# A change to a kernel

A Trainium2 kernel in raw Bass. Each change is traced through the code before it is run; then its result is given, and at the end why.

## The inputs

From the reference program:

~~~python
D_MODEL = 1024
BATCH = 1
SEQ = 256
DEPTH = 2
GRID_W = 64
CTX_LEN = 256
N_MIXERS = 3
Q_BLOCK = 128
ROPE_THETA = 10000.0
NORM_EPS = 1e-6
N_MOD = 6
MLA_HEADS = 8
MLA_Q_LORA = 512
MLA_KV_LORA = 256
MLA_NOPE = 128
MLA_ROPE = 64
MLA_V = 128
CONV_WIDTH = 3
CONV_DIM = D_MODEL
GQA_HEADS = 16
GQA_KV_HEADS = 8
GQA_HEAD_DIM = 128
MOE_GROUPS = 4
MOE_EXPERTS_PER_GROUP = 8
MOE_EXPERTS = MOE_GROUPS * MOE_EXPERTS_PER_GROUP
MOE_TOP_K = 2
MOE_FF = 512
MOE_BLOCK = 128
N_A_LAYERS = DEPTH // 2
N_B_LAYERS = DEPTH - N_A_LAYERS
RMS_EPS = 1e-6
GATED_NORM_EPS = 1e-5
SSM_EXPAND = 2
SSM_D_INNER = SSM_EXPAND * D_MODEL
SSM_HEAD_DIM = 64
SSM_N_HEADS = SSM_D_INNER // SSM_HEAD_DIM
SSM_N_GROUPS = 8
SSM_D_STATE = 128
SSM_CONV = 4
SSM_CHUNK = 128
SSM_CONV_DIM = SSM_D_INNER + 2 * SSM_N_GROUPS * SSM_D_STATE
SSM_IN_DIM = SSM_D_INNER + SSM_CONV_DIM + SSM_N_HEADS
ATT_PATTERNS = ((128, 1), (512, 4), (2048, 16))
ATT_N_GROUPS = len(ATT_PATTERNS)
ATT_HEAD_DIM = 128
def setup_inputs(seed=0):
    out = dict(first_inputs(seed))
    for name, value in second_inputs(seed + 1).items():
        if name != "x":
            out[name + "_2"] = value
    return out
def setup_inputs(seed=0):
    import zlib
    import numpy as np
    out = dict(_drawn_inputs(seed))
    spreads = {}
    factors = {'mla_g_q': 8.0,
     'mla_g_kv': 5.9,
     'a_norm_2': 3.796,
     'ssm_conv_b_2': 4.102,
     'ssm_d_2': 53.328,
     'ssm_norm_2': 5.718,
     'kv_norm_2': 8.0,
     'b_norm_2': 8.0,
     'ffn_norm_2': 5.367}
    for name, (base, spread) in spreads.items():
        noise = np.random.default_rng([zlib.crc32(name.encode()), seed]).standard_normal(out[name].shape)
        drawn = base * np.exp(spread * noise) if base else spread * noise
        out[name] = __import__('jax').numpy.asarray(drawn.astype(out[name].dtype))
    for name, factor in factors.items():
        out[name] = (out[name] * factor).astype(out[name].dtype)
    return out
~~~

## The kernel

This version passes the check below. Parts that the changes do not touch are left out, as marked.

~~~python
import itertools
from contextlib import ExitStack
import numpy as np
import concourse.bass as bass
from concourse import mybir
from concourse.alu_op_type import AluOpType as ALU
F32 = mybir.dt.float32
F32R = mybir.dt.float32r
I32 = mybir.dt.int32
U32 = mybir.dt.uint32
ACT = mybir.ActivationFunctionType
AX = mybir.AxisListType
P = 128
BANK = 512
SLOT = 4096
RING = 6
HALF = SLOT // 2
D = 1024
KD = D // P
# ... lines 20 to 23 left out
MLA_HEADS = 8
# ... lines 25 to 34 left out
EXPERTS = GROUPS * PER_GROUP
# ... lines 36 to 67 left out
    at, out = 0, {}
# ... lines 69 to 75 left out
    at, out = 0, {}
# ... lines 77 to 93 left out
def slots_behind(areas):
    last = {slot: max(n for n, area in areas.items() if area // 2 == slot) for slot in range(RING)}
    free = [slot for slot in range(RING) if max(last[slot], last[(slot + 2) % RING]) < 6 * EXPERTS - 2]
    return min(free, key=lambda slot: max(last[(slot + n) % RING] for n in range(2)))
# ... lines 98 to 100 left out
class Signal:
    def __init__(self, sem, step=1):
        self.sem, self.step, self.n, self.values, self.known = sem, step, 0, {}, False
    def up(self, *key):
        self.n += self.step
        if key:
            self.mark(*key)
        return self.sem, self.step
    def mark(self, *key):
        assert self.known or key not in self.values, key
        assert not self.known or self.values[key] == self.n, key
        self.values[key] = self.n
    def at(self, *key):
        return self.sem, self.values[key] if self.known else 1
    def now(self):
        return self.sem, self.n
    def restart(self):
        self.n, self.known = 0, True
class Gate:
    def __init__(self, engine):
        self.engine, self.passed = engine, {}
    def wait_ge(self, sem, value):
        if value > self.passed.get(sem, 0):
            self.passed[sem] = value
            self.engine.wait_ge(sem, value)
# ... lines 126 to 134 left out
class Arena:
    def __init__(self, tensor, size, rounded):
        self.tensor, self.size, self.at, self.rounded = tensor, size, 0, rounded
    def take_twins(self, *shape):
        at = self.at
        plain = self.take(*shape)
        self.at = at
# ... lines 142 to 160 left out
class Banks:
    def __init__(self, psum, first):
        self.psum, self.first, self.table = psum, first, {}
        self.restart()
    def restart(self):
        self.turn, self.held, self.emptied = 0, set(), [self.first] * len(self.psum)
    def next(self, signal, *key):
        while self.turn in self.held:
            self.turn = (self.turn + 1) % len(self.psum)
        b, self.turn = self.turn, (self.turn + 1) % len(self.psum)
        (before, name), self.emptied[b], self.table[key] = self.emptied[b], (signal, key), b
        return self.psum[b], before.at(*name)
# ... lines 173 to 176 left out
    def of(self, *key):
        return self.psum[self.table[key]]
class Ring:
    def __init__(self, k):
        self.k = k
        self.slots, self.rounded = zip(*[k.twins(f"ring_{i}", [P, SLOT]) for i in range(RING)])
        self.landed = [k.counted(f"ring_landed_{i}", 16) for i in range(RING)]
        self.half_landed = [k.counted(f"half_landed_{i}", 16) for i in range(AREAS)]
        self.spare = {}
        self.restart()
    def restart(self):
        self.number, self.half, self.freed = 0, 0, [None] * RING
# ... lines 189 to 204 left out
class Chunk:
    def __init__(self, k, name, *pieces, split=True, reader=None):
        self.k, self.ring, self.name, self.pieces, self.split, self.reader = k, k.ring, name, pieces, split, reader or k.pe
        self.size = max(first + int(np.prod(shape)) for shape, first, *_ in pieces)
        self.number = 0
    def fetch(self, e, w):
        ring = self.ring
        self.number = ring.number
        slot = self.number % RING
        ring.wait_for(w, ring.freed[slot])
        for n in range(2 if self.split else 1):
            self.before, ring.freed[ring.number % RING] = ring.freed[ring.number % RING], (self.reader, ("free", ring.number))
            ring.number += 1
        for shape, first, source, *part in self.pieces:
            view = shaped(ring.slots[slot][:, first:first + int(np.prod(shape))], shape)
            e.dma_start(part[0](view) if part else view, source).then_inc(*ring.landed[slot].up())
        ring.landed[slot].mark(self.name)
    def landed(self):
        return self.ring.landed[self.number % RING].at(self.name)
    def cut(self, tensors, n=0):
        return [shaped(tensors[(self.number + n) % RING][:, first:first + int(np.prod(shape))], shape)
                for shape, first, *_ in self.pieces]
    def raw(self):
        return self.cut(self.ring.slots)
# ... lines 229 to 232 left out
    def round_scalar(self, e, w):
        ring, n = self.ring, self.size
        w.wait_ge(*self.landed())
        ring.wait_for(w, self.before)
        e.activation(ring.rounded[(self.number + 1) % RING][:, 0:n].bitcast(F32R), ring.slots[self.number % RING][:, 0:n],
                     ACT.Copy).then_inc(*self.k.act.up("high", self.name))
# ... lines 239 to 244 left out
    def round_piece_scalar(self, e, w, q):
        ring, cols = self.ring, slice(q * self.size // 4, (q + 1) * self.size // 4)
        w.wait_ge(*self.landed())
        ring.wait_for(w, self.before)
        e.activation(ring.rounded[(self.number + 1) % RING][:, cols].bitcast(F32R), ring.slots[self.number % RING][:, cols],
                     ACT.Copy).then_inc(*self.k.act.up("high", self.name, q))
# ... lines 251 to 262 left out
class Held:
    def __init__(self, k, name, view, source, freed):
        self.k, self.name, self.number, self.view, self.source, self.freed = k, name, name, view, source, freed
        self.landing = k.counted("landed_" + "_".join(str(part) for part in name), 16)
    def fetch(self, e, w):
        self.freed(w)
        e.dma_start(self.view, self.source).then_inc(*self.landing.up("landed"))
    def landed(self):
        return self.landing.at("landed")
    def raw(self):
        return [self.view]
class Half:
    def __init__(self, k, name, n_k, source):
        self.k, self.ring, self.name, self.n_k, self.source, self.number = k, k.ring, name, n_k, source, 0
        self.first, self.area = name[-1] * n_k, None
    def view(self):
        return self.ring.half_of(self.area).rearrange("p (k n) -> p k n", k=self.n_k)
    def fetch(self, e, w):
        ring = self.ring
        self.number, ring.half = ring.half, ring.half + 1
        freed = ring.halves.get(self.area) or ring.free_of(self.area)
        ring.halves[self.area] = (self.k.pe, ("half free", self.number))
        ring.wait_for(w, freed)
        e.dma_start(self.view(), self.source).then_inc(*ring.half_landed[self.area].up(self.name))
    def landed(self):
        return self.ring.half_landed[self.area].at(self.name)
class Modulation:
    def __init__(self, k, layer, first, steps, row, buffers=None):
        self.k, self.layer, self.first, self.end, self.row, self.chunks = k, layer, first, first + steps, row, {}
        source = k.a["w_mod"][layer].rearrange("(k p) n -> p k n", p=P)
        for at in range(first, self.end):
            name, columns = ("w_mod", layer, at), source[:, :, at * 512:(at + 1) * 512]
            self.chunks[at] = (Held(k, name, buffers[at][0], columns, buffers[at][1]) if buffers
                               else Chunk(k, name, ((KD, 512), 0, columns), split=False))
    def fetch(self, e, w, at):
        self.chunks[at].fetch(e, w)
    def step_tensor(self, e, w, at, turn=True):
        k, chunk = self.k, self.chunks[at]
        bank, emptied = k.banks.next(k.act, "mod row", self.layer, at)
        w.wait_ge(*emptied)
        w.wait_ge(*chunk.landed())
        (weights,) = chunk.raw()
        for i in range(KD):
            j = i % 4
            end = e.matmul(bank[32 * j:32 * j + 32, :], k.silu_cond[:, i, :], weights[:, i, :], start=i < 4, stop=i >= KD - 4)
        end.then_inc(*k.pe.up("mod row", self.layer, at))
        k.pe.mark("free", chunk.number)
        if turn and at > self.first:
            self.turn_tensor(e, w, at - 1)
    def turn_tensor(self, e, w, at):
        k = self.k
        bank, emptied = k.banks.next(k.dve, "mod part", self.layer, at)
        w.wait_ge(*emptied)
        w.wait_ge(*k.act.at("mod row", self.layer, at))
        for t in range(4):
            end = k.turn(e, bank[:, t * P:(t + 1) * P], self.row(at)[:, t * P:(t + 1) * P])
        end.then_inc(*k.pe.up("mod turn", self.layer, at))
    def close_tensor(self, e, w):
        self.turn_tensor(e, w, self.end - 1)
    def step_scalar(self, e, w, at):
        k = self.k
        w.wait_ge(*k.pe.at("mod row", self.layer, at))
        if at - 2 >= self.first:
            w.wait_ge(*k.pe.at("mod turn", self.layer, at - 2))
        bank = k.banks.of("mod row", self.layer, at)
        e.activation(self.row(at), bank[:, :], ACT.Copy).then_inc(*k.act.up("mod row", self.layer, at))
    def step_vector(self, e, w, at):
        k, dve = self.k, self.k.dve
        parts = k.banks.of("mod part", self.layer, at)[:, :].rearrange("p (t j c) -> p t c j", t=4, j=4)[:, :, 0:2, :]
        w.wait_ge(*k.pe.at("mod turn", self.layer, at))
        e.tensor_reduce(k.mod[:, self.layer, 4 * at:4 * at + 4, :], parts, AX.X, ALU.add
                        ).then_inc(*dve.up("mod part", self.layer, at))
    def close_vector(self, e, w):
        k, dve = self.k, self.k.dve
        tiles = slice(4 * self.first, 4 * self.end)
        mod = k.mod[:, self.layer, :, :]
        w.wait_ge(*dve.now())
        e.tensor_tensor(mod[:, tiles, :], mod[:, tiles, :], along(k.col("b_mod")[:, self.layer, tiles], 2), ALU.add
                        ).then_inc(*dve.up("mod", self.layer, self.first))
        for which, (j, norm) in enumerate(((1, "norm_mix"), (4, "norm_ffn"))):
            if tiles.start <= j * KD and (j + 1) * KD <= tiles.stop:
                w.wait_ge(*dve.now())
                e.scalar_tensor_tensor(k.gain[:, self.layer, which, :, :], mod[:, j * KD:(j + 1) * KD, :], 1.0,
                                       along(k.col(norm)[:, self.layer, :], 2), ALU.add, ALU.mult
                                       ).then_inc(*dve.up("gain", self.layer, which))
# ... lines 348 to 401 stand in the diff
        self.at = 2 * (len(steps) - 1)
        assert cond.shape[2] == self.at + 32 and 2 * len(steps) <= 32
        self.chunks = [modulation_chunk(k, layer, at) for layer, at in steps]
    def fetch(self, e, w, n):
        self.chunks[n].fetch(e, w)
    def zero_gpsimd(self, e):
        e.memset(self.cond, 0.0).then_inc(*self.k.pool.up("packed zero"))
    def cond_scalar(self, e, w):
        k = self.k
        w.wait_ge(*k.pool.at("packed zero"))
        w.wait_ge(*k.act.at("silu cond"))
        e.activation(self.cond[:, :, self.at:self.at + 2], k.silu_cond[:, :, 0:2], ACT.Copy).then_inc(*k.act.up("packed cond"))
    def step_tensor(self, e, w, n):
        k, chunk = self.k, self.chunks[n]
        last = n == len(self.steps) - 1
        if n == 0:
# ... lines 418 to 420 left out
            w.wait_ge(*k.act.at("packed cond"))
        bank = k.banks.of("packed rows")
        w.wait_ge(*chunk.landed())
        (weights,) = chunk.raw()
# ... lines 425 to 428 left out
        end.then_inc(*k.pe.up("packed", n))
# ... lines 430 to 432 left out
    def rows_scalar(self, e, w):
        k = self.k
        w.wait_ge(*k.pe.at("packed", len(self.steps) - 1))
        e.activation(self.rows, k.banks.of("packed rows")[:, :], ACT.Copy).then_inc(*k.act.up("packed rows"))
    def turn_tensor(self, e, w):
        k = self.k
        bank, emptied = k.banks.next(k.dve, "packed turned")
        w.wait_ge(*emptied)
        w.wait_ge(*k.act.at("packed rows"))
        for t in range(4):
            end = k.turn(e, bank[:, t * P:(t + 1) * P], self.rows[:, t * P:(t + 1) * P])
        end.then_inc(*k.pe.up("packed turned"))
    def close_vector(self, e, w):
        k, dve = self.k, self.k.dve
        w.wait_ge(*k.pe.at("packed turned"))
        parts = k.banks.of("packed turned")[:, :].rearrange("p (t j s c) -> p s t j c", t=4, j=4, c=2)[:, :, :, :, 0]
        spans = []
        for layer in sorted({layer for layer, _ in self.steps}):
# ... lines 451 to 456 left out
        for layer, tiles in spans:
            mod = k.mod[:, layer, :, 0]
            w.wait_ge(*dve.now())
            e.tensor_tensor(mod[:, tiles], mod[:, tiles], k.col("b_mod")[:, layer, tiles], ALU.add
                            ).then_inc(*dve.up("mod", layer, 4 if layer == 0 else 0))
            for which, (j, norm) in enumerate(((1, "norm_mix"), (4, "norm_ffn"))):
                if tiles.start <= j * KD and (j + 1) * KD <= tiles.stop:
                    w.wait_ge(*dve.now())
                    e.scalar_tensor_tensor(k.gain[:, layer, which, :, 0], mod[:, j * KD:(j + 1) * KD], 1.0,
                                           k.col(norm)[:, layer, :], ALU.add, ALU.mult).then_inc(*dve.up("gain", layer, which))
class Squares:
    def __init__(self, k, name, T, buffers, scale=None):
        self.k, self.name, self.T, self.buffers, self.scale = k, name, T, buffers, scale
# ... lines 470 to 472 left out
    def square_scalar(self, e, w, n, value, ready):
        k = self.k
        w.wait_ge(*ready)
        if n >= len(self.buffers):
            w.wait_ge(*k.pe.at("sum", self.name, n - len(self.buffers)))
# ... lines 478 to 480 left out
        _, emptied = k.banks.next(k.act, "root", self.name)
        k.banks.hold("root", self.name)
        w.wait_ge(*emptied)
    def sum(self, e, n, final):
        buf = self.buffers[n % len(self.buffers)]
        return e.matmul(self.k.banks.of("root", self.name)[:, 0:self.T], self.k.mat(f"ones_{D}"), buf, start=n == 0, stop=final)
    def tile_tensor(self, e, w, n, final):
        k = self.k
        w.wait_ge(*k.act.at("square", self.name, n))
        self.sum(e, n, final).then_inc(*k.pe.up("sum", self.name, n))
# ... lines 491 to 495 left out
class PooledSquares(Squares):
    def __init__(self, k, name, T, buffers, total):
        super().__init__(k, name, T, buffers)
        self.total = total
        self.number, k.n_pooled = k.n_pooled, k.n_pooled + 1
    def square_scalar(self, e, w, n, value, ready):
        k = self.k
        if n == 0:
            e.activation(k.root_of_one[:, self.number:self.number + 1], k.mat("ones")[:, 0:1], ACT.Sqrt).then_inc(*k.act.up())
# ... lines 505 to 516 left out
    def tile_tensor(self, e, w, n, final):
        k = self.k
        if final:
# ... lines 520 to 523 left out
            e.matmul(bank, k.mat(f"ones_{D}"), self.buffers[n % 2], start=False, stop=True
                     ).then_inc(*k.pe.up("sums", self.name))
            k.banks.drop("root", self.name)
class Kernel:
    def __init__(self, nc, ctx, a):
# ... lines 529 to 533 left out
        self.psum = [ctx.enter_context(nc.psum_tensor(f"bank_{i}", [P, BANK], F32)) for i in range(8)]
        self.banks = Banks(self.psum, (self.constants, ("constants",)))
# ... lines 536 to 538 left out
        self.cols, self.rows = self.sb("cols", [P, ncol]), self.sb("rows", [P, nrow])
# ... lines 540 to 544 left out
        self.mod = self.sb("mod", [P, 2, N_MOD * KD, 2])
        self.gain = self.sb("gain", [P, 2, 2, KD, 2])
        self.silu_cond = self.sb("silu_cond", [P, KD, 32])
# ... lines 548 to 551 left out
    def counted(self, name, step=1):
        self.signals.append(Signal(self.ctx.enter_context(self.nc.semaphore(name)), step))
        return self.signals[-1]
    def sb(self, name, shape, dt=F32):
        return self.ctx.enter_context(self.nc.sbuf_tensor(name, shape, dt))
    def twins(self, name, shape):
        at = -(-self.nc.sbuf_base // 32) * 32
# ... lines 559 to 562 left out
    def col(self, name):
        at, shape = self.layout[name]
        return shaped(self.cols[:, at:at + int(np.prod(shape))], shape)
    def row(self, name):
        at, n = self.row_at[name]
        return self.rows[:, at:at + n]
    def mat(self, name):
        return self.mats_rounded[:, MATS.index(name), :]
# ... lines 571 to 577 left out
    def weights(self, name, source, n_k, first, n):
# ... lines 579 to 591 left out
        bank, emptied = self.banks.next(self.pe, "warm", name)
# ... lines 593 to 598 left out
    def turn(self, e, out, in_, rows=P):
        return e.transpose(out, in_, self.mats_rounded[0:rows, 0, 0:rows])
    def product3(self, e, w, out, weights, values, n_k, ready, tiles=None, weights_move=False, start=True, stop=True):
# ... lines 602 to 612 left out
    def linear3_tensor(self, e, w, chunk, tag, first, n, values, n_k, T, empties, tiles=None, after=None):
        pe, (high,), (low,) = self.pe, chunk.high(), chunk.low()
        for t in range(n):
# ... lines 616 to 620 left out
            if t == n - 1:
                ends[1].then_inc(*pe.up("free", chunk.number + 1))
# ... lines 623 to 626 left out
    def halved_linear3_tensor(self, e, w, chunk, tag, first, n, values, n_k, T, empties, tiles, after):
# ... lines 628 to 632 left out
        for half in range(2):
            for t, out in enumerate(outs):
# ... lines 635 to 642 left out
                if half:
                    if t == n - 1:
                        ends[1].then_inc(*pe.up("free", chunk.number + 1))
# ... lines 646 to 648 left out
    def first_linear3_tensor(self, e, w, chunk, outs, weights, values, n_k, tiles, pieces=False):
# ... lines 650 to 661 left out
        end.then_inc(*pe.up("free", chunk.number))
# ... lines 663 to 668 left out
    def first_tiles_tensor(self, e, w, chunk, tag, n, values, n_k, T, empties, tiles, pieces=False):
# ... lines 670 to 676 left out
    def mean_tensor(self, e, w, name, buf, n_k, T, width):
        bank, emptied = self.banks.next(self.act, "root", name)
# ... lines 679 to 682 left out
        end.then_inc(*self.pe.up("sums", name))
    def root_scalar(self, e, w, name, T, free=None, eps=NORM_EPS, out=None):
        if free:
            w.wait_ge(*free)
        w.wait_ge(*self.pe.at("sums", name))
# ... lines 688 to 697 left out
    def norm_parts_vector(self, e, w, tag, value, gain, high, low, chunk=None):
# ... lines 699 to 707 left out
    def norm_parts_scalar(self, e, w, tag, value, high, chunk=None):
        for k in range(KD):
            w.wait_ge(*self.dve.at(tag, "value", k))
            e.activation(high(k).bitcast(F32R), value(k), ACT.Copy).then_inc(*self.act.up(tag, "high", k))
# ... lines 712 to 715 left out
    def modulated_parts_vector(self, e, w, tag, layer, T, high, low, chunk=None):
# ... lines 717 to 731 left out
    def modulated_parts_scalar(self, e, w, tag, layer, T, high, chunk=None):
        for k in range(KD):
            for c in range(T // SEQ):
                cols = slice(c * SEQ, (c + 1) * SEQ)
                w.wait_ge(*self.dve.at(tag, "value", k, c))
                e.activation(high(k)[:, cols].bitcast(F32R), self.A[:, k, cols], ACT.Identity,
                             bias=self.mod[:, layer, k, c:c + 1]).then_inc(*self.act.up(tag, "high", k, c))
# ... lines 739 to 754 left out
class Start:
    def __init__(self, k):
        self.k = k
# ... lines 758 to 761 left out
    def scalar(self, e, w):
# ... lines 763 to 767 left out
        e.activation(k.mats_rounded[:, :, :].bitcast(F32R), k.mats_plain[:, :, :], ACT.Copy).then_inc(*k.act.up("mats rounded"))
        w.wait_ge(*k.pool.at("cond zero"))
        e.activation(k.silu_cond[:, :, 0:2], k.col("cond"), ACT.Silu).then_inc(*k.act.up("silu cond"))
    def tensor(self, e, w):
        w.wait_ge(*self.k.constants.at("constants"))
        w.wait_ge(*self.k.act.at("silu cond"))
    def vector(self, e, w):
        w.wait_ge(*self.k.constants.at("constants"))
    def gpsimd(self, e, w):
        k = self.k
        e.memset(k.silu_cond[:, :, :], 0.0).then_inc(*k.pool.up("cond zero"))
        w.wait_ge(*k.constants.at("constants"))
def k_flat(view):
    return view.rearrange("p a b -> p (a b)")
class Mla:
    def __init__(self, k):
# ... lines 784 to 787 left out
        ar.at = 0
        self.S = [[ar.take(BANK) for _ in range(2)] for _ in range(2)]
        (self.CKV, self.CKV_low), self.KPE = ar.take_twins(2, T), ar.take(2, T)
        (self.QN, self.O_high), self.QR = ar.take_twins(MLA_HEADS, SEQ), ar.take(MLA_HEADS // 2, SEQ)
        self.squared, self.CKV_high = ar.take_twins(2, T)
        self.V, V_rounded = ar.take_twins(4, MLA_HEADS * P)
        self.KN, self.PT = ar.take(2, T), [ar.take(4, SEQ) for _ in range(2)]
        tables_both, self.rot = ar.take(2 * SEQ), ar.take(P)
        self.cos, self.sin = tables_both[:, 0:SEQ], tables_both[:, SEQ:2 * SEQ]
        self.small = ar.take(3, 2, 2)
        self.raw = self.KN[:, 0, :]
        self.O_low = k.A_rounded[:, :, 0:SEQ]
        x_high = V_rounded.rearrange("p a b -> p (a b)").rearrange("p (k t) -> p k t", k=KD)
        self.x_parts = (lambda i: x_high[:, i, :]), (lambda i: k.A_rounded[:, i, :])
# ... lines 802 to 813 stand in the diff
        pe_cols = wd[:, :, n_kv:n_kv + MLA_ROPE]
        self.w_dkv = Chunk(k, "w_dkv", ((KD, n_kv), 0, wd[:, :, 0:n_kv]),
                           ((KD, P), KD * n_kv, pe_cols, lambda v: v[:, :, 0:MLA_ROPE]),
                           ((KD, P), KD * n_kv, pe_cols, lambda v: v[:, :, MLA_ROPE:P]))
# ... lines 818 to 821 left out
        self.w_ukv = Chunk(k, "w_ukv", ((2, 2 * MLA_HEADS * P), 0, wkv))
        self.w_o = [k.weights(("w_o", n), a["mla_w_o"][0], KD, n * 512, 512) for n in range(2)]
        self.squares = PooledSquares(k, "mla out", SEQ, [tables_both[:, 0:SEQ], tables_both[:, SEQ:2 * SEQ]], k.rstd[:, SEQ:])
        self.turned = k.rstd[:, 0:SEQ]
    def sync(self, e, w):
        for at in range(4):
            self.first.fetch(e, w, at)
# ... lines 829 to 846 stand in the diff
        self.w_o[0].fetch(e, w)
        moe.fetch_halves(e, w, 1, 5)
        pass_slots(2)
        self.w_o[1].fetch(e, w)
        moe.fetch_last_steps(e, w)
    def cols_of(self, c):
        return slice(c * SEQ, (c + 1) * SEQ)
    def tensor(self, e, w):
        k, T = self.k, self.T
        pe, act, dve, banks = k.pe, k.act, k.dve, k.banks
        k.mean_tensor(e, w, "mla in", k.A, KD, T, D)
        for at in range(4):
            self.first.step_tensor(e, w, at)
# ... lines 860 to 868 left out
        for c in range(2):
            cols = self.cols_of(c)
            for m in range(3):
# ... lines 872 to 874 left out
                if c and m == 2:
                    ends[1].then_inc(*pe.up("free", self.w_dkv.number + 1))
# ... lines 877 to 891 left out
        for c, chunk in enumerate(self.w_uq):
            by_head = chunk.raw()[0].rearrange("p k (h c) -> p k h c", h=4)
            for t in range(6):
                bank, emptied = banks.next(act, "uq", c, t)
                w.wait_ge(*emptied)
                w.wait_ge(*chunk.landed())
                w.wait_ge(*dve.at("scaled", "cq"))
                for i in range(4):
                    for rows, head, part in (((slice(0, P), t, slice(0, MLA_NOPE)),) if t < 4 else
                                             [(slice(j * MLA_ROPE, (j + 1) * MLA_ROPE), 2 * (t - 4) + j, slice(MLA_NOPE, hw))
# ... lines 902 to 906 left out
                if (c, t) == (0, 3):
                    rotate("k", self.raw, act.at("ckv", 2))
                if t == 5:
                    rotate_query(c, 4)
# ... lines 911 to 916 stand in the diff
        w.wait_ge(*dve.at("ckv low"))
        for t in range(T // P):
            for n in range(2):
# ... lines 920 to 936 left out
        def scores(h):
            kn = self.KN[:, h % 2, :]
            w.wait_ge(*dve.at("turned", (1, 5)))
# ... lines 940 to 954 left out
        def values(h):
# ... lines 956 to 958 left out
            for i in range(4):
                end = e.matmul(bank[:, 0:SEQ], self.V[:, i, h * P:(h + 1) * P], self.PT[h % 2][:, i, :], start=i == 0,
# ... lines 961 to 965 left out
        for h in range(MLA_HEADS):
            if h + 2 < MLA_HEADS:
                keys(h + 2)
            if h + 1 < MLA_HEADS:
# ... lines 970 to 980 stand in the diff
                values(h - 1)
        values(MLA_HEADS - 1)
        self.squares.open_tensor(e, w)
# ... lines 984 to 988 left out
        for n, chunk in enumerate(self.w_o):
# ... lines 990 to 992 left out
    def scalar(self, e, w):
        k, T = self.k, self.T
        pe, act, dve, banks = k.pe, k.act, k.dve, k.banks
        for at, n, view in ((0, SEQ, self.cos), (SEQ, SEQ, self.sin), (2 * SEQ, P, self.rot)):
# ... lines 997 to 1002 left out
        for at in range(4):
            self.first.step_scalar(e, w, at)
        w.wait_ge(*dve.at("mod", 0, 0))
        def high(i, c):
            cols = self.cols_of(c)
            w.wait_ge(*dve.at("mla x", "value", i, c))
            e.activation(self.x_parts[0](i)[:, cols].bitcast(F32R), k.A[:, i, cols], ACT.Identity,
                         bias=k.mod[:, 0, i, c:c + 1]).then_inc(*act.up("mla x", "high", i, c))
# ... lines 1011 to 1025 left out
        e.activation(self.raw, banks.of("ckv", 2)[:, :], ACT.Copy).then_inc(*act.up("ckv", 2))
        scale = float(MLA_NOPE + MLA_ROPE) ** -0.5
        def query(c, t):
            dst = self.QN[:, 4 * c + t, :] if t < 4 else self.QR[:, 2 * c + t - 4, :]
            w.wait_ge(*pe.at("uq", c, t))
# ... lines 1031 to 1036 stand in the diff
                query(c, t)
            if c == 0:
                for i in range(2):
                    w.wait_ge(*dve.at("scaled", "ckv"))
                    e.activation(self.CKV_high[:, i, :].bitcast(F32R), self.CKV[:, i, :], ACT.Copy).then_inc(*act.up())
                act.mark("ckv high")
                self.w_ukv.round_scalar(e, w)
        for t in range(T // P):
            for n in range(2):
                w.wait_ge(*pe.at("v", t, n))
                e.activation(self.V[:, t, n * 512:(n + 1) * 512], banks.of("v", t, n)[:, :], ACT.Copy
                             ).then_inc(*act.up("v", t, n))
        def exps(h):
            for q in range(2):
# ... lines 1051 to 1053 left out
                e.activation(self.S[h % 2][q], banks.of("exp", h, q)[:, :], ACT.Exp, bias=self.small[:, 0, h % 2, q:q + 1],
                             accum_out=self.small[:, 1, h % 2, q:q + 1]).then_inc(*act.up("exp", h, q))
        def turned(h):
            if h >= 2:
                w.wait_ge(*pe.at("o", h - 2))
            for q in range(2):
                w.wait_ge(*pe.at("pt", h, q))
# ... lines 1061 to 1075 stand in the diff
            if h >= MLA_HEADS - 2:
                self.w_o[h - MLA_HEADS + 2].round_scalar(e, w)
        w.wait_ge(*pe.at("packed turned"))
        for m in range(KD):
# ... lines 1080 to 1082 left out
    def vector(self, e, w):
        k, T = self.k, self.T
        pe, act, dve, pool, banks = k.pe, k.act, k.dve, k.pool, k.banks
        k.root_vector(e, w, "mla in", T)
        for at in range(4):
            self.first.step_vector(e, w, at)
        self.first.close_vector(e, w)
        w.wait_ge(*dve.now())
        w.wait_ge(*pe.at("sums", "mla in"))
# ... lines 1092 to 1115 left out
        def scaled(buf, n_k, n, name, gain):
            k.root_vector(e, w, name, n)
            g = k.col(gain)
            for i in range(n_k):
# ... lines 1120 to 1128 stand in the diff
        scaled(self.CKV, 2, T, "ckv", "g_kv")
        def rotate(name, src, ready):
            out = banks.of("rotated", name)[:, 0:SEQ]
            w.wait_ge(*self.tables.at("tables"))
# ... lines 1133 to 1135 left out
            e.tensor_tensor(self.turned[:, :], out, self.sin, ALU.mult).then_inc(*dve.up("rotated", name))
            e.tensor_tensor(src[:, 0:SEQ], src[:, 0:SEQ], self.cos, ALU.mult).then_inc(*dve.up())
            w.wait_ge(*dve.now())
            e.tensor_tensor(src[:, 0:SEQ], src[:, 0:SEQ], self.turned[:, :], ALU.add).then_inc(*dve.up("turned", name))
        rotate("k", self.raw, act.at("ckv", 2))
# ... lines 1141 to 1143 left out
        e.tensor_copy(self.KPE[0:half, 0, :], self.raw[0:half, :]).then_inc(*dve.up())
        e.tensor_copy(self.KPE[half:P, 1, :], self.raw[half:P, :]).then_inc(*dve.up("kpe"))
        for c in range(2):
            if c:
                w.wait_ge(*act.at("ckv high"))
                for i in range(2):
                    e.tensor_tensor(self.CKV_low[:, i, :].bitcast(F32R), self.CKV[:, i, :], self.CKV_high[:, i, :], ALU.subtract
# ... lines 1151 to 1157 stand in the diff
            w.wait_ge(*pe.at("kn", h))
            w.wait_ge(*(pe.at("scores", h - 2, 1) if h >= 2 else dve.at("kpe")))
            e.tensor_copy(self.KN[:, h % 2, :], banks.of("kn", h)[:, :]).then_inc(*dve.up("kn", h))
        def softmax(h):
# ... lines 1162 to 1173 left out
        def values(h):
            out = banks.of("o", h)[:, 0:SEQ]
            w.wait_ge(*pe.at("o", h))
            e.tensor_copy(self.O_high[:, h, :].bitcast(F32R), out).then_inc(*dve.up("o high", h))
            w.wait_ge(*dve.now())
            e.tensor_tensor(self.O_low[:, h, :].bitcast(F32R), out, self.O_high[:, h, :], ALU.subtract
# ... lines 1180 to 1195 stand in the diff
                key_part(h + 2)
            if h + 1 < MLA_HEADS:
                softmax(h + 1)
        self.packed.close_vector(e, w)
# ... lines 1200 to 1211 left out
class Moe:
    def __init__(self, k, layer, T, cap, before, slots):
        self.k, self.layer, self.T, self.cap, self.before, a = k, layer, T, cap, before, k.a
# ... lines 1215 to 1225 left out
        ar.at = 0
# ... lines 1227 to 1235 left out
        self.top, self.total = ar.take(NT, ROUTES), ar.take(NT, ROUTES)
        self.bias = ar.take(ROUTES, PER_GROUP)
# ... lines 1238 to 1246 left out
        ar.at = 2 * SLOT
        held.append(ar.take(SLOT))
        ar.at = 2 * SLOT
# ... lines 1250 to 1256 left out
        self.gate, self.up = (a[n][layer].rearrange("x (h p j) n -> x p h j n", h=2, p=P) for n in ("moe_w_gate", "moe_w_up"))
# ... lines 1258 to 1269 left out
        k, layer = self.k, self.layer
# ... lines 1271 to 1279 left out
    def held_free(self, w, n):
# ... lines 1281 to 1283 left out
        else:
            w.wait_ge(*(k.pe.at("o", MLA_HEADS - 1) if n else k.pe.at("pt", MLA_HEADS - 1, 1)))
# ... lines 1286 to 1289 left out
    def sync(self, e, w):
        self.fetch_halves(e, w, 1 if self.layer else 5, 6 * EXPERTS)
        w.wait_ge(*self.halves[-1].landed())
# ... lines 1293 to 1307 left out
        at = x % TEAM * self.cap
# ... lines 1309 to 1324 left out
        rows = self.h[x][0:cap, :].rearrange("r (p k) -> r k p", k=KF)
# ... lines 1326 to 1353 left out
    def tensor(self, e, w):
        k, layer, T, NT, key = self.k, self.layer, self.T, self.NT, self.key
        pe, act, dve, pool, banks = k.pe, k.act, k.dve, k.pool, k.banks
        for at in (10, 11):
# ... lines 1358 to 1360 left out
        bank, emptied = banks.next(dve, key, "logits")
# ... lines 1362 to 1378 left out
        bank, emptied = banks.next(dve, key, "ranks")
# ... lines 1380 to 1428 left out
        def gate_up(x):
            bank, emptied = banks.next(dve, key, "h", x)
            w.wait_ge(*emptied)
            for n, (gate, up) in enumerate(zip(self.gates[x], self.ups[x])):
                w.wait_ge(*(act if x < TEAM and n == 0 else dve).at(key, "xt", x // TEAM, 2 * n + 1))
                w.wait_ge(*gate.landed())
                w.wait_ge(*up.landed())
                for half, end in zip((gate, up), self.gate_up_tensor(e, bank, self.rows_of(x), n, gate.view(), up.view())):
                    end.then_inc(*pe.up("half free", half.number))
# ... lines 1438 to 1443 left out
        def down(x):
# ... lines 1445 to 1447 left out
            for half in self.downs[x]:
                w.wait_ge(*half.landed())
                tiles = range(half.first, half.first + half.n_k)
                self.down_tensor(e, bank, x % 2, tiles, half.view()).then_inc(*pe.up("half free", half.number))
# ... lines 1452 to 1503 left out
    def scalar(self, e, w):
        k, layer, T, NT, cap, key = self.k, self.layer, self.T, self.NT, self.cap, self.key
        pe, act, dve, banks = k.pe, k.act, k.dve, k.banks
# ... lines 1507 to 1512 left out
        for at in (10, 11):
# ... lines 1514 to 1525 left out
        def silu(x):
# ... lines 1527 to 1554 left out
        first, eps = self.then.first_chunk(), NORM_EPS * NORM_EPS if layer else NORM_EPS
# ... lines 1556 to 1570 left out
    def vector(self, e, w):
        k, layer, T, NT, cap, key = self.k, self.layer, self.T, self.NT, self.cap, self.key
        pe, act, dve, banks = k.pe, k.act, k.dve, k.banks
# ... lines 1574 to 1587 left out
        prob, score, eq, hot, top, total = self.prob, self.score, self.eq, self.hot, self.top, self.total
        e.memset(prob[:, :, 0, GROUPS:], NEG).then_inc(*dve.up())
        bias = k.row(f"route_bias_{layer}")
# ... lines 1591 to 1637 left out
        def weights():
# ... lines 1639 to 1651 left out
        bank = banks.of(key, "ranks")
# ... lines 1653 to 1674 left out
        for at in (10, 11):
# ... lines 1676 to 1750 left out
        k, at = self.k, self.k.X[:, m, 0:self.T]
# ... lines 1752 to 1781 left out
                                    ).then_inc(self.more["landed"].sem, 16)
                    e.dma_start(self.more_views()[2].rearrange("p (k n) -> p k n", k=KF),
                                self.down[bass.ds(x, 1)].rearrange("x p k n -> p (x k) n")
                                ).then_inc(self.more["landed"].sem, 16)
# ... lines 1786 to 1789 left out
        matmul, (rows, turned, x_turned, spare) = self.more["matmul"].sem, self.more_banks()
        gate, up, down = (view.rearrange("p (k n) -> p k n", k=n) for view, n in zip(self.more_views(), (KD, KD, KF)))
# ... lines 1792 to 1837 left out
        scalar, cap, (rows, turned, x_turned, _) = self.more["scalar"].sem, self.cap, self.more_banks()
# ... lines 1839 to 1859 left out
        vector, cap, (rows, turned, x_turned, _) = self.more["vector"].sem, self.cap, self.more_banks()
# ... lines 1861 to 1902 left out
class Conv:
    def __init__(self, k, before):
        self.k, self.before, a = k, before, k.a
        ar = k.arena()
        ar.at = SLOT
        self.C, self.V, total = ar.take(KD, SEQ), ar.take(2, SEQ + 2), ar.take(SEQ)
        ar.at = 3 * SLOT
        (self.Z, self.Z_low), self.Z_high = ar.take_twins(KD, SEQ), ar.take_rounded(KD, SEQ)
        order = [part * D + half for half in (0, 512) for part in (1, 2, 0)]
        self.w_in = [k.weights(("conv in", n), a["conv_w_in"][0], KD, n, 512) for n in order]
        self.w_out = [k.weights(("conv out", n), a["conv_w_out"][0], KD, n * 512, 512) for n in range(2)]
        self.x_parts = k.parts_of_A()
        self.squares = PooledSquares(k, "conv out", SEQ, [k.rstd[:, 0:SEQ], k.rstd[:, SEQ:]], total)
        self.tiles = [((first // P) // KD, (first // P) % KD) for first in order]
# ... lines 1917 to 2020 left out
class Ssm:
    def __init__(self, k, before):
# ... lines 2023 to 2037 left out
        self.rows = k.nc.dram_tensor("ssm_sum_rows", [NC, HEADS, P], F32, kind="Internal").ap()
# ... lines 2039 to 2095 left out
    def sums_tensor(self, e, w):
        k = self.k
        bank, emptied = k.banks.next(k.dve, "ssm sums")
        w.wait_ge(*emptied)
        w.wait_ge(*k.dve.at("ssm adt"))
        n = self.NC * HEADS
        e.matmul(bank[:, 0:n], k.mat("upto"), self.adt.rearrange("p c h -> p (c h)"), start=True, stop=True)
        e.matmul(bank[:, P:P + HEADS], k.mat("ones"), self.adt[:, 0, :], start=True, stop=True).then_inc(*k.pe.up("ssm sums"))
        bank, emptied = k.banks.next(k.act, "ssm sum rows")
        w.wait_ge(*emptied)
        for c in range(self.NC):
            end = e.matmul(bank[0:HEADS, c * P:(c + 1) * P], self.adt[:, c, :], k.mat("upto"), start=True, stop=True)
        end.then_inc(*k.pe.up("ssm sum rows"))
# ... lines 2109 to 2607 left out
class Ffn:
    def __init__(self, k, layer, before):
        self.k, self.layer, self.before, self.key, a = k, layer, before, ("ffn", layer), k.a
        ar = k.arena()
        self.pad = FFN_CONV - 1
        (self.H, self.H_low), self.H_high = ar.take_twins(KFF, SEQ), ar.take_rounded(KFF, SEQ)
        self.PB, self.acc = ar.take(4, 2, SEQ + self.pad), ar.take(4, 2, SEQ)
        w_up = a["ffn_w_up_2"][layer].rearrange("(k p) (j n) -> p k j n", p=P, j=2)
        self.w_up = [Chunk(k, ("ffn up", layer, n), ((KD, 256), 0, w_up[:, :, 0, n * 256:(n + 1) * 256]),
                           ((KD, 256), KD * 256, w_up[:, :, 1, n * 256:(n + 1) * 256])) for n in range(KFF // 2)]
        w_down = a["ffn_w_down_2"][layer].rearrange("(k p) n -> p k n", p=P)
        self.down = [(0, KFF % 4)] + [(f, 4) for f in range(KFF % 4, KFF, 4)]
        self.w_down = [Chunk(k, ("ffn down", layer, n), ((n_k, D), 0, w_down[:, first:first + n_k, :]))
                       for n, (first, n_k) in enumerate(self.down)]
        self.x_parts = k.parts_of_A()
        self.squares = PooledSquares(k, ("ffn out", layer), SEQ, [k.rstd[:, 0:SEQ], k.rstd[:, SEQ:]], ar.take(SEQ))
# ... lines 2624 to 2632 left out
    def tensor(self, e, w):
# ... lines 2634 to 2645 left out
        for n, chunk in enumerate(self.w_up[1:], 1):
            parts = chunk.high(), chunk.low()
            for t in range(2):
                bank, emptied = banks.next(act, key, "up", 2 * n + t)
                w.wait_ge(*emptied)
                for j in range(2):
                    weights = [lambda i, v=v: v[j][:, i, t * P:(t + 1) * P] for v in parts]
# ... lines 2653 to 2662 left out
        for n, (chunk, (first, n_k)) in enumerate(zip(self.w_down, self.down)):
            (high,), (low,), final = chunk.high(), chunk.low(), n + 1 == len(self.down)
            for m in range(KD):
                weights = [lambda i, v=v: v[:, i, m * P:(m + 1) * P] for v in (high, low)]
# ... lines 2667 to 2777 left out
class Dilated:
    def __init__(self, k, before):
# ... lines 2780 to 3050 left out
    def vector(self, e, w):
# ... lines 3052 to 3079 left out
        def probabilities(h, q):
            total, inv = self.small[:, 1, q:q + 1], self.small[:, 2, q:q + 1]
# ... lines 3082 to 3132 left out
class Finish:
    def __init__(self, k, before):
        self.k, self.before = k, before
        self.stored = k.counted("result_stored", 16)
# ... lines 3137 to 3280 left out
~~~

## The check

Each version is built for the chip and then run in the instruction-level simulator with its race detector on. The run must end, and the outputs must be finite and agree with the reference within bounds. A version can fail by a data race, a semaphore race, a deadlock, NaN or inf, wrong values, a read of memory that it has not written, or a refusal by the build. The simulator fills memory that was never written with NaN and refuses most reads of bytes that still belong to an earlier tile.

## Change 1, to the kernel above

~~~diff
--- before.py
+++ after.py
@@ -348,54 +348,6 @@
 def modulation_chunk(k, layer, at, reader=None):
     columns = k.a["w_mod"][layer].rearrange("(k p) n -> p k n", p=P)[:, :, at * BANK:(at + 1) * BANK]
     return Chunk(k, ("w_mod", layer, at), ((KD, BANK), 0, columns), split=False, reader=reader)
-class SummedSteps:
-    def __init__(self, k, layer, first, sums, rows):
-        self.k, self.layer, self.first, self.sums, self.rows = k, layer, first, sums, rows
-        assert len(sums) == 4
-        self.chunks = [modulation_chunk(k, layer, first + n, k.dve) for n in range(4)]
-    def fetch(self, e, w, n):
-        self.chunks[n].fetch(e, w)
-    def step_vector(self, e, w, n, tiles=range(KD)):
-        k, dve, chunk, total = self.k, self.k.dve, self.chunks[n], self.sums[n]
-        w.wait_ge(*chunk.landed())
-        w.wait_ge(*k.act.at("silu cond"))
-        (weights,) = chunk.raw()
-        for i in tiles:
-            if i == 0:
-                e.tensor_scalar(total, weights[:, i, :], k.silu_cond[:, i, 0:1], None, ALU.mult).then_inc(*dve.up())
-            else:
-                w.wait_ge(*dve.now())
-                e.scalar_tensor_tensor(total, weights[:, i, :], k.silu_cond[:, i, 0:1], total, ALU.mult, ALU.add
-                                       ).then_inc(*dve.up())
-        if tiles[-1] == KD - 1:
-            dve.mark("free", chunk.number)
-            dve.mark("step sum", self.layer, n)
-    def sums_tensor(self, e, w):
-        k = self.k
-        bank, emptied = k.banks.next(k.act, "step sums", self.layer)
-        w.wait_ge(*emptied)
-        w.wait_ge(*k.dve.at("step sum", self.layer, 3))
-        for n, total in enumerate(self.sums):
-            end = e.matmul(bank[32 * n:32 * n + 32, :], k.mat("ones")[:, 0:32], total, start=True, stop=True)
-        end.then_inc(*k.pe.up("step sums", self.layer))
-    def rows_scalar(self, e, w):
-        k = self.k
-        w.wait_ge(*k.pe.at("step sums", self.layer))
-        e.activation(self.rows, k.banks.of("step sums", self.layer)[:, :], ACT.Copy).then_inc(*k.act.up("step sums", self.layer))
-    def turn_tensor(self, e, w):
-        k = self.k
-        bank, emptied = k.banks.next(k.dve, "turned sums", self.layer)
-        w.wait_ge(*emptied)
-        w.wait_ge(*k.act.at("step sums", self.layer))
-        for t in range(4):
-            end = k.turn(e, bank[:, t * P:(t + 1) * P], self.rows[:, t * P:(t + 1) * P])
-        end.then_inc(*k.pe.up("turned sums", self.layer))
-    def close_vector(self, e, w):
-        k, tiles = self.k, slice(4 * self.first, 4 * self.first + 16)
-        w.wait_ge(*k.pe.at("turned sums", self.layer))
-        by_step = k.banks.of("turned sums", self.layer)[:, :].rearrange("p (t n c) -> p n t c", t=4, c=32)[:, :, :, 0]
-        out, bias = (x.rearrange("p (n t) -> p n t", t=4) for x in (k.mod[:, self.layer, tiles, 0], k.col("b_mod")[:, self.layer, tiles]))
-        e.tensor_tensor(out, by_step, bias, ALU.add).then_inc(*k.dve.up("turned sums", self.layer))
 class PackedSteps:
     def __init__(self, k, steps, cond, rows):
         self.k, self.steps, self.cond, self.rows = k, steps, cond, rows
@@ -802,12 +754,10 @@
         self.q_parts = [lambda i, x=x: x(i)[:, 0:SEQ] for x in self.x_parts]
         pt = k_flat(self.PT[0])
         early = [pt[:, 0:512], pt[:, 512:1024]]
-        late = k_flat(self.PT[1])
         self.first = Modulation(k, 0, 0, 4, lambda at: early[at % 2])
-        self.summed = SummedSteps(k, 0, 4, [*early, late[:, 0:512], late[:, 512:1024]], tables_both)
-        steps = [(0, 8), (0, 9), *((1, at) for at in range(10))]
+        steps = [*((0, at) for at in range(4, 10)), *((1, at) for at in range(10))]
         self.packed = PackedSteps(k, steps, ar.take(KD, 2 * len(steps) + 30), k.rstd[:, :])
-        self.at_head = {0: (0, 1), 1: (2, 3), 2: (4,), 3: (5, 6), 4: (7, 8), 5: (9,), 6: (10, 11), 7: ()}
+        self.at_head = {h: (2 * h + 2, 2 * h + 3) if h < 7 else () for h in range(MLA_HEADS)}
         self.w_dq = k.weights("w_dq", a["mla_w_dq"][0], KD, 0, MLA_Q_LORA)
         wd = a["mla_w_dkv"][0].rearrange("(k p) n -> p k n", p=P)
         n_kv = MLA_KV_LORA
@@ -829,18 +779,18 @@
         for chunk in (self.w_dq, self.w_dkv, *self.w_uq):
             chunk.fetch(e, w)
         for n in range(2):
-            self.summed.fetch(e, w, n)
+            self.packed.fetch(e, w, n)
         self.w_ukv.fetch(e, w)
         def pass_slots(n):
             for _ in range(n):
                 self.k.ring.skip()
         pass_slots(2)
         for n in (2, 3):
-            self.summed.fetch(e, w, n)
+            self.packed.fetch(e, w, n)
         moe = self.later[0]
         moe.open_areas()
         moe.fetch_halves(e, w, 0, 1)
-        for first in range(0, 12, 4):
+        for first in range(4, 16, 4):
             pass_slots(2)
             for n in range(first, first + 4):
                 self.packed.fetch(e, w, n)
@@ -911,6 +861,7 @@
                 if (c, t) == (1, 0):
                     rotate_query(0, 5)
             pe.mark("free", chunk.number)
+            self.packed.step_tensor(e, w, c)
         by_head = [weights.rearrange("p k (h j c) -> p k h j c", j=2, c=P)
                    for (weights,) in (self.w_ukv.high(), self.w_ukv.low())]
         w.wait_ge(*act.at("ckv high"))
@@ -970,11 +921,7 @@
                 scores(h + 1)
             for n in self.at_head[h]:
                 self.packed.step_tensor(e, w, n)
-            if h == 0:
-                self.summed.sums_tensor(e, w)
             turns(h)
-            if h == 1:
-                self.summed.turn_tensor(e, w)
             if h == MLA_HEADS - 1:
                 self.packed.turn_tensor(e, w)
             if h:
@@ -1031,6 +978,7 @@
             e.activation(dst, banks.of("uq", c, t)[:, 0:SEQ], ACT.Copy, scale=scale).then_inc(*act.up("uq", c, t))
         query(0, 0)
         query(0, 1)
+        self.packed.cond_scalar(e, w)
         k.root_scalar(e, w, "ckv", T, dve.at("scaled", "cq"))
         for c in range(2):
             for t in range(2 if c == 0 else 0, 6):
@@ -1061,15 +1009,12 @@
                 e.activation(self.PT[h % 2][:, :, q * P:(q + 1) * P],
                              banks.of("pt", h, q)[:, :].rearrange("p (k q) -> p k q", k=4), ACT.Copy
                              ).then_inc(*act.up("pt", h, q))
-        self.packed.cond_scalar(e, w)
         w.wait_ge(*dve.at("turned", (1, 5)))
         w.wait_ge(*pe.at("rotated", (1, 5)))
         exps(0)
         for h in range(MLA_HEADS):
             if h + 1 < MLA_HEADS:
                 exps(h + 1)
-            if h == 0:
-                self.summed.rows_scalar(e, w)
             turned(h)
             if h == MLA_HEADS - 2:
                 self.packed.rows_scalar(e, w)
@@ -1120,9 +1065,7 @@
                 e.scalar_tensor_tensor(buf[:, i, :], buf[:, i, :], g[:, i:i + 1], k.rstd[:, 0:n], ALU.mult, ALU.mult
                                        ).then_inc(*dve.up())
             dve.mark("scaled", name)
-        self.summed.step_vector(e, w, 0)
         scaled(self.CQ, 4, SEQ, "cq", "g_q")
-        self.summed.step_vector(e, w, 1)
         for m in range(2):
             w.wait_ge(*pe.at("ckv", m))
             e.tensor_copy(self.CKV[:, m, :], banks.of("ckv", m)[:, :]).then_inc(*dve.up("ckv", m))
@@ -1151,7 +1094,6 @@
                                     ).then_inc(*dve.up())
                 dve.mark("ckv low")
                 self.w_ukv.rest_vector(e, w)
-                self.summed.step_vector(e, w, 2)
             for t in (4, 5):
                 rotate((c, t), self.QR[:, 2 * c + t - 4, :], act.at("uq", c, t))
         def key_part(h):
@@ -1180,16 +1122,12 @@
                             ).then_inc(*dve.up("o low", h))
             dve.mark("o", h)
         last = MLA_HEADS - 1
-        self.summed.step_vector(e, w, 3, range(0, 4))
         key_part(0)
         key_part(1)
         softmax(0)
-        self.summed.step_vector(e, w, 3, range(4, KD))
         for h in range(MLA_HEADS):
             if h == last:
                 self.w_o[0].rest_vector(e, w)
-            if h == 2:
-                self.summed.close_vector(e, w)
             if 2 <= h:
                 values(h - 2)
             if h + 2 < MLA_HEADS:
~~~

### Trace

1. Diff in order.
 - Hunk 1 deletes `SummedSteps`.
 - Hunk 2 drops `late` and `summed`. The packed list becomes (0,4)..(0,9) and (1,0)..(1,9), 16 steps. The arena take goes from (8,54) to (8,62). `at_head` becomes h → (2h+2, 2h+3), and () at 7.
 - Hunk 3 changes the fetches: packed 0,1, then `w_ukv`, then packed 2,3, then 4..15 in fours.
 - Hunk 4 (tensor) adds `packed.step_tensor(e, w, c)` after each `w_uq` chunk.
 - Hunk 5 (tensor) removes the sums matmuls and their turn.
 - Hunks 6 and 7 (scalar) move `cond_scalar` up behind `query(0, 1)` and remove `rows_scalar` of the sums.
 - Hunks 8 to 10 (vector) remove the four summed steps and their close.

2. Shapes. `self.at = 2 * (len(steps) - 1)` gives 30. The take is 2·16+30 = 62 wide, so `cond.shape[2] == self.at + 32` holds at 62 and `2 * len(steps) <= 32` holds at 32. A 32-wide window starting at 30−2n puts the condition pair at column 2n: columns 30..61 for n=0, 0..31 with the pair at 30 for n=15. The slicing lines 425 to 428 are left out, but `close_vector` unpacks `(t j s c)` with 512 = 4·4·16·2, so s has exactly 16 places. The take grows by 8·8·4 = 256 bytes per partition. The arena's size is not printed, so no total can be formed.

3. Which steps run, and when? PE runs 0 and 1 at c=0 and c=1, then h=0: 2,3; h=1: 4,5; h=3: 8,9; h=6: 14,15; h=7: none. Every index appears once, in order. `last` is n=15 at h=6; the old last step, 11, was also at h=6. `rows_scalar` still sits after `turned(6)` and waits for `pe.at("packed", len(self.steps) - 1)`, and `turn_tensor` still sits at h=7.

4. Ring numbers, taking `w_dq` and `w_dkv` as split and `w_uq` as unsplit (its uses are `raw()` and one "free" mark). First chunks: 0..3; `w_dq` 4,5; `w_dkv` 6,7; `w_uq` 8,9; packed 0,1: 10,11 in slots 4,5. Then `w_ukv` 12,13; a skip 14,15; packed 2,3: 16,17 in slots 4,5; a skip; packed 4..7: 20..23 in slots 2..5; 8..11: 26..29; 12..15: 32..35. The deleted order made the same number of fetches with the same split, so `w_o` and the areas keep their numbers. The reader changes from `k.dve` to the default `k.pe`. The old packed chunks already used that reader, so the "free" mark in the left-out tail of `step_tensor` serves the new ones.

5. Can SP's queue stop for ever? Fetch 10 waits for `w_dq`'s release, which precedes the `w_uq` loop on PE. `w_ukv` needs `w_dkv`'s release, also earlier. Fetch 16 waits for free 10, given by PE's step 0 after c=0. Fetch 22 (packed 6, needed at h=2) waits for free 16 from h=0. Fetch 26 (packed 8, h=3) waits for free 20 from h=1. Fetch 32 (packed 12, h=5) waits for free 26 from h=3. Each release comes at least two heads before the use. The MoE half between 17 and 20 formerly stood ahead of a chunk needed at h=0; number 20 is now needed at h=1, so that half has more room. No cycle.

6. Cycle between PE and ScalarE over the condition? PE's step 0 waits for `act.at("packed cond")`. ScalarE reaches it after `query(0, 0)` and `query(0, 1)`, which need only "uq" (0,0) and (0,1), both issued before step 0. `cond_scalar` further waits for `packed zero` and `silu cond`. The memset's place in the GpSimd code is left out. Had `cond_scalar` stayed below the queries of c=1, PE would have waited on itself; the move settles that.

7. Banks. Step 0 takes "packed rows" and, by the use of `banks.of("packed rows")` at every step, holds it; the hold begins before uq c=1 instead of at h=0. Does a rotation over seven banks jam?
 - Order from the loop: uq00, uq01, root ckv, uq02, uq03, rotated k, uq04, uq05, rotated (0,4), packed rows, uq10, rotated (0,5), uq11..
 - Packed rows takes uq01's bank, which `query(0, 1)` empties. uq10 takes the bank of root ckv, which ScalarE's `root_scalar` of "ckv" empties. uq12 takes the bank of rotated k, emptied by VectorE after `scaled(self.CKV, ...)`, whose sums PE made right after uq01.
 - A later turn takes uq10's bank. ScalarE empties it after `w_ukv.round_scalar`, which needs only fetch 12.
 - V tiles are emptied by ScalarE in order.
 - In the heads: kn0, kn1, two exp, kn2, two exp, then pt takes kn0's bank, which `key_part(0)` copied out. Later heads already ran with this bank held. No jam.

8. Accumulation across steps. The bank stays open over 16 steps with other groups between, in other banks. The Trainium skill's PSUM page says that a `first_mm` clears the bits of its own bank only and that the bits persist. The hold keeps other groups out of this bank, so the partial sums survive.

9. Lost waits on VectorE. `step_vector` carried many `dve.now()` waits, and the Vector engine page warns that its DRAIN does not make a same-engine read-after-write safe. What stood behind them?
 - `scaled(self.CQ...)` opens with `root_vector`, and the ckv call used the same path with no summed step directly in front.
 - After `w_ukv.rest_vector` comes `rotate((1, 4), ...)`, which reads PSUM and QR, waits for tables and the rotation, and has its own `dve.now()` before the add. Its write of `turned` follows the preceding rotation's add just as t=5 follows t=4, where no summed step ever stood; lines 1133 to 1135 are left out.
 - `key_part(0)` overwrites KN[0], which is `raw`, and waits for `dve.at("kpe")`.
 - `key_part(1)` writes KN[1] for the first time.

10. Memory that the sums used. PT[0] is now only the row buffer of `self.first`. Its reads are PE transposes, issued before the "pt" transposes that `turned(0)` waits for; the TensorE page says matmuls complete in program order. PT[1] has no early user. `tables_both` loses one writer, so the cosines and sines lose a hazard.

11. Who now writes `mod` tiles 16..31 of layer 0? `packed.close_vector`, whose layer-0 span should be 16..40; lines 451 to 456 build spans from `self.steps` and are left out. Its key `4 if layer == 0 else 0` fits a span that starts at step 4. For `norm_ffn`, 16 ≤ 32 and 40 ≤ 40, so the gain is still written. `norm_mix` of layer 0 does not fit, nor did it before. Is the gate (tiles 16..23) read too early now that it lands at the end? The bias add of layer 0 is followed by `w.wait_ge(*dve.now())` before its gain and again before layer 1, so it is finished before `close_vector` ends. The reads in the MLA tail on VectorE come behind it; other readers' waits are left out. No printed line still uses a "turned sums" or "step sums" key.

12. Weighing. Counts, slots, banks and the order of `cond_scalar` all close on printed lines. The remainder is unseen: the arena's limit, the place of the memset, and waits in the output tail. The riskiest new access is PE's early `step_tensor(0)` reading `cond`; the moved `self.packed.cond_scalar(e, w)` with the wait on "packed cond" closes it. The forecast is a pass.

Verdict before the run: it passes the check (chance of passing: 86 in 100).

### Result

The version passed the check. It also gave the right result on a Trainium2 chip.

## Why change 1 passed

A near version deadlocked:

~~~text
DeadlockException: Deadlock detected!
simulate(): machine quiescent with 18 timeline(s) still parked — deadlock:
  core 0 I-14551: parked on SemWait { wait: SyncWait { sync_type: semaphore, id: 100, ant_name: Some("matmul_done"), wait_mode: sem_ge_imm, wait_value: Some(30), wait_reg: None }, receive_overhead_ns: 8 }
  core 0 I-1612: parked on SemWait { wait: SyncWait { sync_type: semaphore, id: 101, ant_name: Some("scalar_done"), wait_mode: sem_ge_imm, wait_value: Some(69), wait_reg: None }, receive_overhead_ns: 12 }
[cut]
~~~

From that version to this one:

~~~diff
--- before.py
+++ after.py
@@ -979,4 +979,5 @@
         query(0, 0)
         query(0, 1)
+        self.packed.cond_scalar(e, w)
         k.root_scalar(e, w, "ckv", T, dve.at("scaled", "cq"))
         for c in range(2):
@@ -1009,5 +1010,4 @@
                              banks.of("pt", h, q)[:, :].rearrange("p (k q) -> p k q", k=4), ACT.Copy
                              ).then_inc(*act.up("pt", h, q))
-        self.packed.cond_scalar(e, w)
         w.wait_ge(*dve.at("turned", (1, 5)))
         w.wait_ge(*pe.at("rotated", (1, 5)))
~~~

The riskiest addition is `self.packed.step_tensor(e, w, c)` inside the `w_uq` loop. Its first trip, n=0, waits for `k.act.at("packed cond")` on TensorE, and TensorE's uq tiles of c=1 stand behind that wait.

The line that keeps it right is `self.packed.cond_scalar(e, w)` directly after `query(0, 1)`. The queries ahead of it wait only for "uq" (0,0) and (0,1), which TensorE issues before step 0. Nothing that `cond_scalar` itself waits for, "packed zero" and "silu cond", comes from TensorE's later work.

The near version had the call after all queries and the V copies. ScalarE then had to pass `query(1, 0)`, which waits for `pe.at("uq", 1, 0)`, before it could write the condition, while TensorE waited for the condition before producing that tile.

The message shows I-14551 parked on `matmul_done` at 30 and I-1612 parked on `scalar_done` at 69. It names no engines; likely these are ScalarE at `query(1, 0)` and TensorE at step 0. The two versions differ only in this call's place.

The rule comes from the code: an engine cannot reach an increment that stands behind a wait which itself needs that increment.

The trace in hindsight. The forecast was right. Step 6 decided it: it named the wait cycle that the near version met and the move that removes it.

Step 5 is false in "Each release comes at least two heads before the use". That holds for fetches 22, 26 and 32, but fetch 10 is released before the `w_uq` loop and used inside it, and fetch 16 is released by step 0 after c=0 and used at h=0. The releases still precede the uses, so no cycle follows.

Step 12 is false in "all close on printed lines": the split of `w_dq` and `w_uq`, the hold of the "packed rows" bank and the place of the "ckv" sums are on left-out lines.

Steps 2, 4, 6, 7, 9 and 11 leaned on left-out lines: the arena size, the split of some chunks, the memset's place, the bank hold and the "ckv" sums, waits in `rotate` and the spans. The pass settles these for the simulator, and the chip gave the right result.

To carry over. When a step that waits on another engine's result is moved earlier in a queue, check that the producer can reach its increment without needing anything the waiting engine issues after that step.
